# A change to a kernel

A Trainium2 kernel in Tile. Each change is traced through the code before it is run; then its result is given, and at the end why.

## The inputs

From the reference program:

~~~python
D_MODEL = 1024
BATCH = 1
SEQ = 256
DEPTH = 1
DA_HEADS = 8
DA_HEAD_DIM = 64
DA_V_DIM = 2 * DA_HEAD_DIM
DA_QK_W = DA_HEADS * 2 * DA_HEAD_DIM
DA_V_W = DA_HEADS * DA_V_DIM
Q_BLOCK = 128
DIL_PAIRS = ((128, 1), (512, 4), (2048, 16))
DIL_HEADS_PER_GROUP = 4
DIL_HEADS = DIL_HEADS_PER_GROUP * len(DIL_PAIRS)
DIL_HEAD_DIM = 64
DIL_W = DIL_HEADS * DIL_HEAD_DIM
DIL_OUT_W = DIL_HEADS_PER_GROUP * DIL_HEAD_DIM
N_BRANCH = 2
IN_COLS = 2 * DA_QK_W + DA_V_W + 3 * DIL_W + N_BRANCH * D_MODEL
ROPE_THETA = 500000.0
ROT_DIM = 16
D_FF = 2816
EPS = 1e-6
NEG = -1e30
N_META = 16
D_HY = 512
HY_GROUPS = 8
HY_SHORT = 3
HY_EMB = 33
HY_BANDS = (HY_EMB - 1) // 2
HY_FFN = 64
HY_TARGET = 1e-2
HY_DECAY_HI = 0.3
HY_DECAY_LO = 1.5
D_RG = 1024
RG_HEADS = 8
RG_HEAD_DIM = D_RG // RG_HEADS
RG_CONV = 4
RG_C = 8.0
PEER_HEADS = 8
N_KEYS = 128
N_EXPERTS = N_KEYS * N_KEYS
D_KEY = 256
D_HALF = D_KEY // 2
PEER_TOPK = 16
PEER_CHUNK = 16
D_IN = 3 * D_HY + 2 * D_RG + 2 * D_MODEL
def setup_inputs(seed=0):
    out = dict(first_inputs(seed))
    for name, value in second_inputs(seed + 1).items():
        if name != "x":
            out[name + "_2"] = value
    return out
def setup_inputs(seed=0):
    import zlib
    import numpy as np
    out = dict(_drawn_inputs(seed))
    spreads = {}
    factors = {'g_final_2': 8.287,
     'g_mix_2': 2.815,
     'b_gate_2': 7.675,
     'hy_conv_b_2': 2.895,
     'hy_b1_2': 2.889,
     'hy_freq_2': 8.0,
     'rg_gate_b_2': 27.47,
     'g_ffn_2': 30.728,
     'rg_conv_b_2': 6.03}
    for name, (base, spread) in spreads.items():
        noise = np.random.default_rng([zlib.crc32(name.encode()), seed]).standard_normal(out[name].shape)
        drawn = base * np.exp(spread * noise) if base else spread * noise
        out[name] = __import__('jax').numpy.asarray(drawn.astype(out[name].dtype))
    for name, factor in factors.items():
        out[name] = (out[name] * factor).astype(out[name].dtype)
    return out
~~~

## The kernel

This version passes the check below. Parts that the changes do not touch are left out, as marked.

~~~python
import math
from contextlib import ExitStack
from itertools import chain
import numpy as np
import concourse.bass as bass
from concourse import mybir
from concourse._compat import with_exitstack
F32 = mybir.dt.float32
F32R = mybir.dt.float32r
BF16 = mybir.dt.bfloat16
I32 = mybir.dt.int32
U32 = mybir.dt.uint32
AF = mybir.ActivationFunctionType
ALU = mybir.AluOpType
AX = mybir.AxisListType
PSUM = bass.MemoryType.PSUM
D = 1024
T = 256
META = 16
L = T + META
# ... lines 21 to 26 left out
SWAP = list(range(8, 16)) + list(range(8)) + list(range(16, 32))
HALVES = (slice(0, 512), slice(512, 1024))
FREE_ACC, FREE_MM = ("tr", "tr", "acc", "acc"), ("tr", "tr", "mm", "mm")
DA_SCALE = 0.125
LAM_INIT = 0.8 - 0.6 * math.exp(-0.3 * 0)
TC = ((0, 91), (91, 91), (182, 90))
NF = L + 1
FC = 91
RAW, NH, NL, AHEAD = 3, 4, 4, 4
MAGIC = 12582912.0
INV2PI = float(np.float32(1.0 / (2.0 * math.pi)))
TWO_PI = 2.0 * math.pi
PI_A = float(np.float32(6.28125))
PI_B = float(np.float32(TWO_PI - 6.28125))
PI_C = float(np.float32(TWO_PI - 6.28125 - float(np.float32(TWO_PI - 6.28125))))
PRE1, PREM, PRE2, MIX, FFN = range(5)
POST1, POSTM, POST2, FINAL = range(4)
def _col_blocks(w, nk, per):
    k, c = w.shape
    a = w.reshape(nk, 128, c // (128 * per), per, 128).transpose(2, 1, 3, 0, 4)
    return a.reshape(-1, 128, 1024)
def _row_blocks(w):
    return w.reshape(-1, 128, 1024)
def _ffn_stream(w_gu, w_down):
    gu = _col_blocks(w_gu, 8, 1)
    dn = _row_blocks(w_down)
    out = []
    for j in range(NFF):
        out += [gu[j], gu[NFF + j]]
        if 0 < j < NFF - 2:
# ... lines 57 to 63 stand in the diff
    w = a["w_in"][0]
# ... lines 65 to 81 stand in the diff
    w = a["w_in_2"][0]
    hy, rx, rg, gl = np.split(w, np.cumsum([1536, 1024, 1024]), axis=1)
    units += list(_col_blocks(rx, 8, 1))
    hyb = _col_blocks(hy, 8, 1)
    units += list(hyb[4:]) + list(hyb[:4])
    ho = _col_blocks(a["hy_out_2"][0], 4, 2)
    units += list(_col_blocks(gl, 8, 1)) + list(ho[:3])
    units += list(_col_blocks(rg, 8, 1)) + list(ho[3:]) + list(_col_blocks(a["rg_out_2"][0], 8, 1))
    units += list(_row_blocks(a["w_out_2"][0]))
    units += list(_col_blocks(a["peer_wq_2"][0], 8, 1))
    units = np.stack(units)
    u = a["peer_u_2"][0].reshape(128, 128, 8, 128).transpose(1, 3, 2, 0).reshape(128, 128, 1024)
    v = a["peer_v_2"][0].reshape(128, 128, 1024).transpose(1, 0, 2)
    v = np.concatenate([v[124:], v[:124]], axis=0)
    return units, np.ascontiguousarray(u), np.ascontiguousarray(v)
COLS = {}
def _columns(a):
    parts = []
    n = 0
    def put(name, x):
        nonlocal n
        COLS[name] = n
        n += x.shape[1]
        parts.append(x.astype(np.float32, copy=False))
    def chan(x):
        return np.ascontiguousarray(x.reshape(-1, 128).T)
    def pad(x):
        return np.concatenate([x, np.zeros((128 - x.shape[0], x.shape[1]), np.float32)], axis=0)
# ... lines 110 to 114 left out
    put("g_subln", a["g_subln"][0][:, None])
    put("g_pre", np.concatenate([chan(a[n]) for n in ("g_pre_ffn1", "g_pre_mix", "g_pre_ffn2", "g_mix_2",
                                                      "g_ffn_2")], axis=1))
    lam = np.stack([a["lambda_q1"][0], a["lambda_q2"][0], a["lambda_k1"][0], a["lambda_k2"][0]], axis=1)
# ... lines 119 to 126 left out
    mlp = np.stack([a["hy_b1_2"][0], a["hy_freq_2"][0, 0], a["hy_b2_2"][0], a["hy_freq_2"][0, 1]], axis=1)
    put("mlp", pad(mlp))
    return np.concatenate(parts, axis=1)
def _constants():
    import ml_dtypes
    c = {}
    c["ident"] = np.eye(128, dtype=np.float32)
# ... lines 134 to 136 left out
    for win, dil in ((128, 1), (512, 4), (2048, 16)):
        ok = ((q - k) % dil == 0) & (np.abs(q - k) <= win // 2)
        masks.append(np.where(ok, 0.0, NEG))
# ... lines 140 to 166 left out
    z = np.concatenate([tt, np.cos(bands * w), -np.sin(bands * w)], axis=-1).astype(np.float32)
    c["zT"] = np.ascontiguousarray(z.T)
    c["iota"] = np.broadcast_to(np.arange(128, dtype=np.float32), (128, 128)).copy()
    return c
def host_layout(a):
# ... lines 172 to 178 left out
    d["cols"] = _columns(a)
    d["hy_w1"] = a["hy_w1_2"][0]
    d["hy_w2"] = a["hy_w2_2"][0]
    d["hy_w3"] = np.concatenate([a["hy_w3_2"][0], a["hy_b3_2"]], axis=0)
# ... lines 183 to 187 left out
class Stream:
    def __init__(self, nc, pool, srcs):
# ... lines 190 to 193 left out
        self.pool_every = 0
    def load_to(self, n):
        while self.loaded < min(n, len(self.src)):
# ... lines 197 to 200 left out
    def split_to(self, n):
        nc = self.nc
        while self.done < min(n, len(self.src)):
            i = self.done
            self.load_to(i + 1)
            raw = self.raw.pop(i)
            h = self.pool.tile([128, 1024], F32R, tag="wh", name="wh", bufs=NH)
            lo = self.pool.tile([128, 1024], F32R, tag="wl", name="wl", bufs=NL)
            nc.scalar.copy(h, raw)
            eng = nc.gpsimd if self.pool_every and i % self.pool_every == 0 else nc.vector
            eng.tensor_tensor(lo, raw, h.bitcast(F32), op=ALU.subtract)
            self.out[i] = (h, lo)
            self.done += 1
            self.load_to(i + 1 + RAW)
    def next(self, ahead=AHEAD):
        i = self.used
        self.used += 1
        self.split_to(i + ahead)
        return self.out.pop(i)
class Pump:
    def __init__(self):
        self.active = []
    def add(self, gen):
        self.active.append(gen)
    def step(self):
        for g in list(self.active):
            try:
                next(g)
            except StopIteration:
                self.active.remove(g)
    def drain(self):
        while self.active:
            self.step()
@with_exitstack
def body(ctx, tc, a, o, upto=99):
    nc = tc.nc
    ctx.enter_context(tc.manual_schedule())
    P0 = ctx.enter_context(tc.tile_pool(name="p0", bufs=1))
    PS = ctx.enter_context(tc.tile_pool(name="ps", bufs=1, space=PSUM))
    ws = Stream(nc, P0, [a["ws"], a["us"], a["vs"]])
    pump = Pump()
    def psum(tag):
        return PS.tile([128, 512], F32, tag=tag, name=tag, bufs={"mm": 2, "acc": 3, "od": 1, "tr": 2}[tag])
    def accs():
        return [psum("acc"), psum("acc"), psum("acc"), psum("od")]
    def cols(name, i=0, n=1):
        k = COLS[name] + i
        return col_t[:, k:k + n]
# ... lines 249 to 252 left out
    def gemm_w(out, w, xs, nk=8, base=0):
        h, lo = w
        for n in range(nk):
            sl = slice((base + n) * 128, (base + n + 1) * 128)
            mm3(out, h[:, sl], lo[:, sl], xs[0][n], xs[1][n], n == 0, n == nk - 1)
    def gemm_pair(outs, xs, shared=False):
        ws_ = [ws.next(), ws.next(AHEAD - 1)]
        for low in range(2):
            for n, k in enumerate(KORD):
                sl = slice(k * 128, k * 128 + 128)
                for i in range(2):
                    h, lo = ws_[i]
                    if low:
                        nc.tensor.matmul(outs[i], lo[:, sl], xs[0][k], start=False,
                                         stop=n == 7 and not (shared and i == 0))
                    else:
                        nc.tensor.matmul(outs[i], h[:, sl], xs[0][k], start=n == 0 and not (shared and i), stop=False)
                        nc.tensor.matmul(outs[i], h[:, sl], xs[1][k], start=False, stop=False)
    def keep_busy(n, pt):
        for _ in range(n):
            nc.tensor.matmul(pt[:, :128], ident, ident, start=True, stop=True)
    def gemm_rows(acc, w, xh, xl, start, stop):
        h, lo = w
        for tt in range(2):
            ts_ = slice(tt * 128, tt * 128 + 128)
            for hf in range(2):
                cs = slice(hf * 512, hf * 512 + 512)
                mm3(acc[2 * tt + hf], xh[:, ts_], xl[:, ts_], h[:, cs], lo[:, cs], start, stop)
    def split(h, lo, src, eng=None):
        nc.scalar.copy(h, src)
        (eng or nc.vector).tensor_tensor(lo, src, h.bitcast(F32), op=ALU.subtract)
    xctx = ctx.enter_context(ExitStack())
    PX = xctx.enter_context(tc.tile_pool(name="px", bufs=1))
    ident = P0.tile([128, 128], F32, name="ident")
    col_t = P0.tile([128, a["cols"].shape[1]], F32, name="col_t")
# ... lines 288 to 291 left out
    for tt in range(2):
        for sl in HALVES:
            (nc.scalar if tt else nc.sync).dma_start(x[:, tt, sl], a["x"][tt * 128:tt * 128 + 128, sl])
    nc.gpsimd.dma_start(ident, a["ident"])
    ws.load_to(2)
    nc.sync.dma_start(col_t, a["cols"])
# ... lines 298 to 302 left out
    def gain(i, pool):
        g = pool.tile([128, D], F32, tag="gain", name="gain", bufs=1)
        nc.gpsimd.dma_start(g, a["gains"][i:i + 1, :].to_broadcast([128, D]))
        return g
    xs_all = ([hT[:, k, :] for k in range(8)], [lT[:, k, :] for k in range(8)])
    xs_x = ([hT[:, k, META:L] for k in range(8)], [lT[:, k, META:L] for k in range(8)])
# ... lines 309 to 312 left out
    def row_sum(pool, src, p=128):
        sq = pool.tile([128, D], F32, tag="junk", name="junk", bufs=1)
        r = pool.tile([128, 1], F32, tag="rstd", name="rstd", bufs=4)
        nc.scalar.activation(sq[:p], src, AF.Square, scale=1.0 / 32.0, accum_out=r[:p])
        return r[:p]
    def finish(acc, ops):
        for n, i in ((0, 0), (0, 1), (1, 0), (1, 1), (0, 2), (0, 3), (1, 2), (1, 3)):
            (h, lo), xh, xl = ops[n]
            ts_, cs = slice(i // 2 * 128, i // 2 * 128 + 128), slice(i % 2 * 512, i % 2 * 512 + 512)
            mm3(acc[i], xh[:, ts_], xl[:, ts_], h[:, cs], lo[:, cs], False, n == 1)
    class RowNorm:
        def __init__(self, pool, src, junk, factor=1.0):
            self.src, self.sq = src, junk
            self.k, self.eps = 1.0 / (32.0 * factor), EPS / (factor * factor)
            self.ss = pool.tile([128, 2], F32, tag="ssq2", name="ssq2", bufs=4)
            self.r = pool.tile([128, 1], F32, tag="rstd", name="rstd", bufs=4)
        def half(self, hf):
            nc.scalar.activation(self.sq, self.src(hf), AF.Square, scale=self.k, accum_out=self.ss[:, hf:hf + 1])
            if hf == 0:
                nc.gpsimd.tensor_scalar(self.ss[:, :1], self.ss[:, :1], self.eps, None, op0=ALU.add)
        def root(self):
            nc.gpsimd.tensor_tensor(self.r, self.ss[:, :1], self.ss[:, 1:2], op=ALU.add)
            nc.gpsimd.tensor_tensor(self.r, self.r, nhalf[:, :1], op=ALU.pow)
            return self.r
    def close(pool, acc, g, factor, gi, tags, early=lambda n: None, fills=(), rest=20):
        pts = [psum(t) for t in tags]
# ... lines 339 to 343 left out
        def gained(tt):
            for hf, sl in enumerate(HALVES):
                nc.vector.tensor_tensor(ys[tt][:, sl], acc[2 * tt + hf], g[:, sl], op=ALU.mult)
        def update(tt, r):
            for sl in HALVES:
                nc.vector.scalar_tensor_tensor(x[:, tt, sl], ys[tt][:, sl], r, x[:, tt, sl], op0=ALU.mult, op1=ALU.add)
        def added(tt):
            for hf, sl in enumerate(HALVES):
                nc.vector.tensor_tensor(x[:, tt, sl], acc[2 * tt + hf], x[:, tt, sl], op=ALU.add)
        def turn(tt, r, act):
            y = ys[tt]
            nc.vector.tensor_scalar(y[:, HALVES[0]], x[:, tt, HALVES[0]], r, None, op0=ALU.mult)
            if act:
                nc.scalar.activation(y[:, HALVES[1]], x[:, tt, HALVES[1]], AF.Copy, scale=r)
            else:
                nc.vector.tensor_scalar(y[:, HALVES[1]], x[:, tt, HALVES[1]], r, None, op0=ALU.mult)
            if tt == 0:
                outs.extend(fill() for fill in fills)
                keep_busy(8 if acc is None else 6 if g is None else rest, pts[0])
            for k in range(8):
                c = k % 2 * T + tt * 128
                nc.tensor.transpose(pts[k // 2][:, c:c + 128], y[:, k * 128:k * 128 + 128], ident)
# ... lines 366 to 388 left out
        r1 = nx[1].root()
        early(1)
        turn(1, r1, True)
        early(2)
        for k in KORD:
            c = k % 2 * T
            evac_norm(pts[k // 2][:, c:c + T], k, gi, META, T)
    def evac_norm(src, k, gi, c0, n):
        h, lo = hT[:, k, c0:c0 + n], lT[:, k, c0:c0 + n]
        g = cols("g_pre", gi * 8 + k)
        nc.scalar.activation(h, src, AF.Copy, scale=g)
        nc.vector.scalar_tensor_tensor(lo, src, g, h.bitcast(F32), op0=ALU.mult, op1=ALU.subtract)
    def norm_meta(pool, gi):
# ... lines 402 to 409 left out
        pt = psum("tr")
        for k in range(8):
            nc.tensor.transpose(pt[:, k * META:k * META + META], meta[:, k * 128:k * 128 + 128], ident[:META, :META])
# ... lines 413 to 417 left out
    def ffn(pool, gpost, gi, tags, fills, rest):
        acc = accs()
        hs = {}
        def down(j):
            ah, al = hs.pop(j)
            gemm_rows(acc, ws.next(), ah, al, j == 0, j == NFF - 1)
        for j in range(NFF):
            pt = psum("mm")
            if j:
                gemm_w(pt[:, :T], ws.next(), xs_x)
                gemm_w(pt[:, T:], ws.next(), xs_x)
            else:
                gemm_pair((pt[:, :T], pt[:, T:]), xs_x, True)
# ... lines 431 to 437 left out
            hs[j] = (ah, al)
            if 0 < j < NFF - 2:
                down(j - 1)
            pump.step()
        pump.drain()
        down(NFF - 3)
        finish(acc, [(ws.next(AHEAD - n), *hs.pop(j)) for n, j in enumerate((NFF - 2, NFF - 1))])
# ... lines 445 to 464 left out
    def filt_mlp(HP):
# ... lines 466 to 474 left out
        for n, (w, src) in enumerate(((w1, zT), (w2, hd[:64]))):
            pt = psum("tr")
            nc.tensor.matmul(pt[:64, :L], w, src, start=True, stop=True)
            yield
            nc.vector.tensor_scalar(hr, pt[:64, :L], cols("mlp", 2 * n)[:64], cols("mlp", 2 * n + 1)[:64],
# ... lines 480 to 484 left out
    def taps(i, tags):
        t0, n = TC[i]
        pts = [psum(t) for t in tags]
        for j in range(2):
            nc.tensor.matmul(pts[j][:n], hd[:, t0:t0 + n], w3[:, j * 512:j * 512 + 512], start=True, stop=True)
        return pts
    def taps_fill(i, tags):
        pts = taps(i, tags)
        def out():
            for j in range(2):
                nc.scalar.copy(kraw[:, i, j], pts[j][:91])
        return out
    mctx = ctx.enter_context(ExitStack())
    MC = mctx.enter_context(tc.tile_pool(name="mc", bufs=1))
# ... lines 499 to 501 left out
    ropeC = MC.tile([128, T], F32, name="ropeC")
# ... lines 503 to 506 left out
    nlam = MC.tile([128, 1], F32, name="nlam")
    def mixer_tables(FP):
        nc.gpsimd.dma_start(posi, a["pos"].to_broadcast([128, T]))
# ... lines 510 to 515 left out
        nc.vector.tensor_scalar(ang, ang, cols("inv"), None, op0=ALU.mult)
# ... lines 517 to 520 left out
        range_reduce(FP, ropeC, ang, math.pi / 2, [128, T])
        nc.scalar.activation(ropeS, ropeS, AF.Sin)
        nc.scalar.activation(ropeC, ropeC, AF.Sin)
        nc.vector.tensor_scalar(ropeS, ropeS, cols("sign"), None, op0=ALU.mult)
        yield
        nc.gpsimd.memset(ones, 1.0)
        nc.gpsimd.tensor_tensor(lprod, cols("lam", 0, 2)[:64], cols("lam", 2, 2)[:64], op=ALU.mult)
        yield
        lps = psum("tr")
        nc.tensor.matmul(lps[:, :2], ones, lprod, start=True, stop=True)
        yield
        nc.scalar.activation(lexp, lps[:, :2], AF.Exp)
        nc.vector.tensor_tensor(nlam, lexp[:, 1:2], lexp[:, 0:1], op=ALU.subtract)
        nc.vector.tensor_scalar(nlam, nlam, -LAM_INIT, None, op0=ALU.add)
    def first_splits(n):
        ws.pool_every = 1
        ws.split_to(n)
        ws.pool_every = 0
    with tc.tile_pool(name="ffn1", bufs=1) as FP:
        close(FP, None, None, 1.0, PRE1, FREE_ACC, first_splits)
        tables = mixer_tables(FP)
        next(tables)
        pump.add(chain(tables, filt_mlp(FP)))
        ffn(FP, gain(POST1, FP), PREM, FREE_MM, [lambda: taps_fill(0, ("acc", "acc"))], 10)
    if upto == 1:
        return dump()
    with tc.tile_pool(name="mix", bufs=1) as MP:
        va = MP.tile([128, 2, D], F32, tag="va", name="va")
        ov = MP.tile([128, 2, 8, 128], F32, name="ov")
        oaH = MP.tile([128, 8, T], F32R, name="oaH")
        oaL = MP.tile([128, 8, T], F32R, name="oaL")
        vz = MP.tile([128, 2, 12, 64], F32, name="vz")
        acc = accs()
        for n, k in enumerate(KORD):
            gemm_rows(acc, ws.next(), hT[:, k, META:L], lT[:, k, META:L], n == 0, n == 7)
        for tt in range(2):
            for hf in range(2):
                sl = slice(hf * 512, hf * 512 + 512)
                if hf:
                    nc.scalar.copy(va[:, tt, sl], acc[2 * tt + hf])
                else:
                    nc.vector.tensor_copy(va[:, tt, sl], acc[2 * tt + hf])
        preload(AF.Exp)
# ... lines 564 to 578 stand in the diff
            res.append(qr)
            yield
        def scores(qr, mask):
            out = [psum("acc") for _ in range(2)]
            if mask is not None:
                for c in range(2):
                    nc.tensor.matmul(out[c], identb, masks[:, mask].rearrange("p q t -> p (q t)"),
                                     start=True, stop=False)
            for qt in range(2):
                for c in range(2):
                    ps_ = slice(c * 64, c * 64 + 64)
# ... lines 590 to 602 stand in the diff
            for qt in range(2):
                for kc in range(2):
                    nc.tensor.transpose(v[:, kc, qt * 128:qt * 128 + 128],
                                        src[:, qt, kc * 128:kc * 128 + 128], ident)
            return v
        def diff_head(h, qk):
            res = []
            yield from rope_pair(qk, res)
# ... lines 611 to 627 stand in the diff
            aT = MP.tile([128, 2, T], F32, tag="aT", name="aT", bufs=2)
            nc.scalar.copy(aT, v)
            yield
            pv = psum("tr")
            for qt in range(2):
                for kc in range(2):
# ... lines 634 to 653 stand in the diff
            nc.gpsimd.tensor_tensor(sv, sv, nhalf, op=ALU.pow)
# ... lines 655 to 661 stand in the diff
            for i in range(4):
                pt = psum("tr")
                for j in range(2):
                    for qt in range(2):
                        n = (2 * j + qt) * 128
                        nc.tensor.transpose(pt[:, n:n + 128], ov[:, qt, 2 * i + j, :], ident)
                yield
                v = pt.rearrange("p (h t) -> p h t", h=2)
                hs, lo = oaH[:, 2 * i:2 * i + 2, :], oaL[:, 2 * i:2 * i + 2, :]
                nc.scalar.activation(hs, v, AF.Copy, scale=cols("g_subln"))
                nc.vector.scalar_tensor_tensor(lo, v, cols("g_subln"), hs.bitcast(F32), op0=ALU.mult,
# ... lines 673 to 679 stand in the diff
            pump.step()
# ... lines 681 to 697 stand in the diff
            nc.vector.tensor_tensor(m, m, ls[:, 2], op=ALU.add)
            nc.vector.reciprocal(m, m)
            yield
            nc.vector.tensor_tensor(mx, mx, m[:, None, :, :].to_broadcast([128, 3, 2, 2]), op=ALU.mult)
        def dil_scores(s, g, qk):
            res = []
            yield from rope_pair(qk, res)
            yield
            sc = scores(res[0], g)
            yield
# ... lines 708 to 717 stand in the diff
            wts = weights(mx, ls)
            next(wts)
            yield
            while s and lock[:1] != [2]:
                yield
            od = psum("od")
            part = MP.tile([128, 3, 2, 2, 64], F32, tag="part", name="part", bufs=2)
            vs, es = {}, {}
            def weigh(g0, g1):
                nc.vector.tensor_tensor(part[:, g0:g1], od[:, :(g1 - g0) * T].rearrange(
                    "p (g q c e) -> p g q c e", q=2, c=2, e=64),
                    mx[:, g0:g1, :, :, None].to_broadcast([128, g1 - g0, 2, 2, 64]), op=ALU.mult)
            for n in range(8):
                next(wts, None)
                if n == 6:
                    weigh(0, 2)
                    od = psum("acc")
                if 1 <= n <= 6:
                    es[n - 1] = MP.tile([128, 2, T], F32, tag="eT", name="eT", bufs=2)
                    nc.scalar.copy(es[n - 1], vs.pop(n - 1))
                if n < 6:
                    vs[n] = transpose4(e[:, n // 2, :, n % 2, :])
                if n >= 2:
                    gg, c = divmod(n - 2, 2)
                    eT = es.pop(n - 2)
                    for qt in range(2):
                        o0 = (gg % 2) * T + qt * 128 + c * 64
                        for kc in range(2):
                            nc.tensor.matmul(od[:, o0:o0 + 64], eT[:, kc, qt * 128:qt * 128 + 128],
                                             vz[:, kc, 4 * gg + 2 * s + c, :],
                                             start=n in (2, 6) and qt == 0 and kc == 0,
                                             stop=n in (5, 7) and qt == 1 and kc == 1)
# ... lines 750 to 757 stand in the diff
            for qt in range(2):
                nc.tensor.transpose(pt[:, qt * 128:qt * 128 + 128],
                                    part[:, 0, qt].rearrange("p c e -> p (c e)"), ident)
# ... lines 761 to 779 stand in the diff
            pump.step()
            qk_block(qk, 1)
            pump.add(dil_scores(s, g, qk))
            pump.step()
            if n == 2:
                pump.add(subln())
                for gg in range(3):
                    pt = psum("mm")
                    for kh in range(2):
                        h, lo = ws.next()
                        for tt in range(2):
                            for k in range(4):
                                kk = 4 * kh + k
                                tsl = slice(META + tt * 128, META + tt * 128 + 128)
                                mm3(pt[:, tt * T:tt * T + T], hT[:, kk, tsl], lT[:, kk, tsl],
                                    h[:, k * 256:k * 256 + 256], lo[:, k * 256:k * 256 + 256],
# ... lines 796 to 815 stand in the diff
            split(hT[:, c:c + 2, META:L], lT[:, c:c + 2, META:L], m)
        for b in range(4):
            if b % 2 == 0:
                w = ws.next()
            pt = psum("tr" if b % 2 else "mm")
            for j in range(2):
                gemm_w(pt[:, j * T:j * T + T], w, dxs, nk=2, base=2 * (2 * (b % 2) + j))
# ... lines 823 to 829 stand in the diff
        merge_out()
        acc = accs()
        g = gain(POSTM, MP)
        for k in range(6):
            gemm_rows(acc, ws.next(), hT[:, k, META:L], lT[:, k, META:L], k == 0, False)
        finish(acc, [(ws.next(AHEAD - n), hT[:, k, META:L], lT[:, k, META:L]) for n, k in enumerate((6, 7))])
        close(MP, acc, g, 1.0, PRE2, FREE_ACC, fills=[lambda: taps_fill(1, ("mm", "mm"))], rest=12)
    mctx.close()
    if upto == 2:
        return dump()
    hctx = ctx.enter_context(ExitStack())
    PH = hctx.enter_context(tc.tile_pool(name="ph", bufs=1))
    dft = PH.tile([91, 2, 3, NF], F32, name="dft")
    idft = PH.tile([91, 2, 3, T], F32, name="idft")
    spec = PH.tile([91, 2, 3, 512], F32, name="spec")
    nc.gpsimd.dma_start(dft, a["dft"])
    nc.gpsimd.dma_start(idft, a["idft"])
    cdec = PH.tile([128, 16], F32, name="cdec")
    ncd = PH.tile([128, 16], F32, name="ncd")
    def rg_decay():
        for _ in range(3):
            yield
        lam = cols("rg_lam", 0, 16)
        nc.vector.tensor_scalar(cdec, lam, -1.0, None, op0=ALU.mult)
        nc.vector.tensor_tensor(cdec, cdec, lam, op=ALU.min)
        nc.scalar.activation(cdec, cdec, AF.Exp)
# ... lines 856 to 863 left out
    def filt(HP):
# ... lines 865 to 872 left out
        kb = HP.tile([91, 512], F32, name="kb")
        for i, (t0, n) in enumerate(TC):
            if i < 2:
                src = [kraw[:n, i, j] for j in range(2)]
            else:
                src = [pt[:n] for pt in taps(i, ("tr", "tr"))]
            yield
            nc.vector.tensor_tensor(kf[:n], src[0], decay[:n, i], op=ALU.mult)
            nc.vector.tensor_tensor(kb[:n], src[1], decay[:n, i], op=ALU.mult)
            if i == 0:
                nc.vector.tensor_copy(kb[0:1], skip)
            nc.gpsimd.tensor_tensor(ks[:n, i], kf[:n], kb[:n], op=ALU.add)
            nc.gpsimd.tensor_tensor(kd[:n, i], kb[:n], kf[:n], op=ALU.subtract)
            yield
        def spectrum(part, f, tag):
            pt = psum(tag)
            for i, (t0, n) in enumerate(TC):
                nc.tensor.matmul(pt[:FC], dft[:n, part, i, f * FC:(f + 1) * FC], (ks, kd)[part][:n, i],
                                 start=i == 0, stop=i == 2)
            return lambda: nc.scalar.copy(spec[:, part, f], pt[:FC])
        for part in range(2):
            for f in range(3):
                if part and f == 2:
                    fills.append(lambda: spectrum(1, 2, "mm"))
                    return
                out = spectrum(part, f, "tr")
# ... lines 899 to 902 left out
    with tc.tile_pool(name="ffn2", bufs=1) as FP:
        pump.add(chain(rg_decay(), norm_meta(FP, MIX), filt(FP)))
# ... lines 905 to 908 left out
    with tc.tile_pool(name="b2", bufs=1) as BP:
# ... lines 910 to 916 left out
        def rg_taps(b, first):
            for d in range(2):
                out = xc[d][:, b, :]
                for j in ((0,) if first else (1, 2, 3)):
                    off = 3 - j if d == 0 else 3 + j
                    src = rxp[:, b, off:off + L]
                    w = cols("rg_w", (d * 4 + j) * 8 + b)
                    if first:
                        nc.gpsimd.tensor_scalar(out, src, w, cols("rg_b", d * 8 + b), op0=ALU.mult, op1=ALU.add)
                    else:
                        nc.vector.scalar_tensor_tensor(out, src, w, out, op0=ALU.mult, op1=ALU.add)
        def rg_conv():
            for b in range(9):
                while got["rx"] <= min(b, 7):
# ... lines 931 to 941 left out
        def gate_mm(d, gate_w, b):
            pts = []
            for g in range(2):
                pt = psum("od" if b % 2 and g else "acc")
                nc.tensor.matmul(pt[:, :L], gate_w[:, g * 8 + b, :], xc[d][:, b, :], start=True, stop=True)
                pts.append(pt)
            return pts
        def gate_out(d, pts, b):
            for g, dst in ((0, rr), (1, ii)):
                nc.scalar.activation(dst[:, b, :], pts[g][:, :L], AF.Sigmoid,
                                     bias=cols("gate_b", (d * 2 + g) * 8 + b))
        def rg_gates(d, gate_w):
            for b in range(8):
                while got["conv"] < min(b + 3, 8):
                    yield
                pts = gate_mm(d, gate_w, b)
                yield
                gate_out(d, pts, b)
        def rg_input(d, per):
            first = 0 if d == 0 else L - 1
            for b0 in range(0, 8, per):
                for b in range(b0, b0 + per):
                    c = d * 8 + b
                    nc.scalar.activation(aa[:, b, :], rr[:, b, :], AF.Exp, scale=ncd[:, c:c + 1])
                    nc.scalar.activation(rr[:, b, :], rr[:, b, :], AF.Tanh, scale=cdec[:, c:c + 1])
# ... lines 967 to 987 left out
        def gate_sigmoid(b):
            t = glg[b // 8][:, b % 8, :]
            nc.scalar.activation(t, t, AF.Sigmoid, bias=cols("b_gate", b))
        def rg_chain():
# ... lines 992 to 995 left out
            pts = {}
            for b in range(10):
                if b < 8:
                    rg_scan(0, b)
                if b >= 2:
                    gate_out(1, pts.pop(b - 2), b - 2)
                if 1 <= b < 9:
                    pts[b - 1] = gate_mm(1, gw, b - 1)
                got["sig"] = b < 9
                if b >= 2 and late:
                    gate_sigmoid(late.pop(0))
                yield
            yield from rg_input(1, 2)
            while late:
                gate_sigmoid(late.pop(0))
# ... lines 1011 to 1016 left out
        pump.add(rg_conv())
        pump.add(rg_chain())
        first = [psum("mm"), psum("mm")]
        gemm_pair([pt[:, :L] for pt in first], xs_all)
        for b in range(8):
            if b < 2:
                pt = first[b]
            else:
                pt = psum("mm")
                ws.pool_every = 2
                gemm_w(pt[:, :L], ws.next(), xs_all)
            nc.scalar.copy(rxp[:, b, 3:3 + L], pt[:, :L])
            pump.step()
# ... lines 1030 to 1037 left out
        def hyena():
            for i, (t0, n) in enumerate(TC):
                pt = psum("tr")
                for c in range(4):
                    nc.tensor.transpose(pt[:n, c * 128:c * 128 + 128], hu[:, 4 + c, t0:t0 + n], ident)
                yield
                nc.scalar.copy(vt[:n, i], pt[:n])
            yield
            for f in range(3):
                pts = []
                for part in range(2):
                    pt = psum("tr")
                    for i, (t0, n) in enumerate(TC):
                        nc.tensor.matmul(pt[:FC], dft[:n, part, i, f * FC:(f + 1) * FC], vt[:n, i],
                                         start=i == 0, stop=i == 2)
                    pts.append(pt)
# ... lines 1054 to 1056 left out
                nc.scalar.copy(us[:, 0], pts[0][:FC])
                nc.scalar.copy(us[:, 1], pts[1][:FC])
# ... lines 1059 to 1064 left out
                nc.vector.tensor_tensor(kd, kd, tmp[:, 1], op=ALU.subtract)
                yield
            for c in range(4):
                pt = psum("tr")
                for n in range(6):
                    part, f = divmod(n, 3)
                    nc.tensor.matmul(pt[:, :T], spec[:, part, f, c * 128:c * 128 + 128], idft[:, part, f],
# ... lines 1072 to 1077 left out
        for n in range(12):
            blk = 4 + n if n < 8 else n - 8
            pt = psum("mm")
            gemm_w(pt[:, :L], ws.next(), xs_all)
            t = hyp[n % 2]
            nc.scalar.copy(t[:, 1:1 + L], pt[:, :L])
            out = hu[:, n, :]
            for j in range(3):
                w = cols("hy_w", j * 12 + blk)
                if j == 0:
                    nc.vector.tensor_scalar(out, t[:, 0:L], w, cols("hy_b", blk), op0=ALU.mult, op1=ALU.add)
# ... lines 1089 to 1092 left out
            if n == 9:
                pump.add(hyena())
            pump.step()
        for b in range(16):
            if b % 8 == 0:
                glg.append(BP.tile([128, 8, T], F32, tag="rxp" if b else "glg", name=f"glg{b // 8}"))
            pt = psum("mm")
            gemm_w(pt[:, :T], ws.next(), xs_x)
            if got["sig"]:
                nc.scalar.activation(glg[b // 8][:, b % 8, :], pt[:, :T], AF.Sigmoid, bias=cols("b_gate", b))
            else:
                nc.scalar.copy(glg[b // 8][:, b % 8, :], pt[:, :T])
                late.append(b)
            if b >= 14:
                ws.split_to(ws.used + AHEAD)
            pump.step()
        while got["hy"] < 4:
            pump.step()
        ws.pool_every = 2
        while late[:1] and late[0] < 8:
            gate_sigmoid(late.pop(0))
        hxs = ([hyH[:, k, :] for k in range(4)], [hyL[:, k, :] for k in range(4)])
        th = BP.tile([128, 8, T], F32, tag="hu", name="th")
        def hy_out(i):
            pt = psum("mm")
            w = ws.next()
            for j in range(2):
                gemm_w(pt[:, j * T:j * T + T], w, hxs, nk=4, base=4 * j)
            nc.vector.tensor_tensor(th[:, 2 * i:2 * i + 2, :], pt.rearrange("p (a t) -> p a t", a=2),
                                    glg[0][:, 2 * i:2 * i + 2, :], op=ALU.mult)
        for i in range(3):
            hy_out(i)
            pump.step()
            pump.step()
        while not got["roots"]:
            pump.step()
# ... lines 1129 to 1131 left out
        for b in range(8):
            pt = psum("mm")
            gemm_w(pt[:, :T], ws.next(), xs_x)
            y = BP.tile([128, T], F32, tag="mg", name="yg", bufs=2)
            nc.scalar.activation(y, pt[:, :T], AF.Gelu_apprx_tanh)
            ys.append(y)
            pump.step()
            while ys and got["scan"] > b + 1 - len(ys):
                k, y = b + 1 - len(ys), ys.pop(0)
                nc.vector.tensor_tensor(y, y, xc[0][:, k, META:], op=ALU.mult)
                split(yrH[:, k, :], yrL[:, k, :], y)
        ws.pool_every = 0
        hy_out(3)
        merged = []
        def merge_out():
            c, m = merged.pop(0)
            split(hT[:, c, META:L], lT[:, c, META:L], m)
        rxs = ([yrH[:, k, :] for k in range(8)], [yrL[:, k, :] for k in range(8)])
        for c in range(8):
            pt = psum("mm")
            gemm_w(pt[:, :T], ws.next(), rxs)
# ... lines 1153 to 1155 left out
            merged.append((c, m))
# ... lines 1157 to 1160 left out
        for k in range(6):
            gemm_rows(acc, ws.next(), hT[:, k, META:L], lT[:, k, META:L], k == 0, False)
# ... lines 1163 to 1167 left out
    res = nc.dram_tensor("res", (T, D), F32, kind="Internal").ap()
# ... lines 1169 to 1177 left out
        pt = psum("mm")
# ... lines 1179 to 1188 left out
    with tc.tile_pool(name="route", bufs=1) as RP:
# ... lines 1190 to 1212 left out
        for b in range(16):
# ... lines 1214 to 1219 left out
            qb = RP.tile([128, T], F32, tag="qb", name="qb", bufs=3)
# ... lines 1221 to 1286 left out
        ws.pool_every = 0
    with tc.tile_pool(name="dense", bufs=1) as GP:
# ... lines 1289 to 1319 left out
        ws.pool_every = 4
# ... lines 1321 to 1343 left out
        for i in range(left // 2):
            experts_in(n_in[0] + i, lambda: paced(2 * i))
            paced(2 * i + 1)
            if i == left // 2 - 2:
                pump.drain()
# ... lines 1349 to 1391 left out
    data = host_layout({k: np.asarray(v) for k, v in inputs.items()})
# ... lines 1393 to 1401 left out
~~~

## The check

Each version is built for the chip and then run in the instruction-level simulator with its race detector on. The run must end, and the outputs must be finite and agree with the reference within bounds. A version can fail by a data race, a semaphore race, a deadlock, NaN or inf, wrong values, a read of memory that it has not written, or a refusal by the build. The simulator fills memory that was never written with NaN and refuses most reads of bytes that still belong to an earlier tile. Tile gives a tile its slot at its first write; tiles of one tag take their slots in the order in which the code first writes them, while other ready work may be reordered; a deadlock over slots is found when the kernel is built. The race detector takes semaphore waits and drains, with what follows from them, as order. Queue order serves between TensorE's matmuls and transposes, except in the row-tile case below; on another engine it does not order a compute instruction's write after an earlier compute instruction's read, whatever the distance. It also counts as data races, when nothing orders them, two engines on one PSUM bank and 32-partition quadrant, reads included; two matmuls from different row tiles of one tiling mode into one bank and quadrant; and two Pool instructions in which different Q7 cores both read or both write the same 16 partitions, the cores being counted from each operand's start partition. A wait on an engine's compute instruction covers its earlier compute instructions. Most reads of SBUF or PSUM bytes last written under another tensor's name are refused, padding included.

## Change 1, to the kernel above

~~~diff
--- before.py
+++ after.py
@@ -57,7 +57,6 @@
             out.append(dn[j - 1])
     out += dn[NFF - 3], dn[NFF - 2], dn[NFF - 1]
     return out
-GATES_A = 2
 MIX_ORDER = [(0, 0), (0, 1), (0, 2), (1, 0), (1, 1), (1, 2)]
 def _stream(a):
     units = _ffn_stream(a["w_gu1"][0], a["w_down1"][0])
@@ -65,17 +64,16 @@
     qa, ka, va, qd, kd, vd, ga, gb = np.split(w, np.cumsum([1024, 1024, 1024, 768, 768, 768, 1024]), axis=1)
     units += [_row_blocks(va)[k] for k in KORD]
     qb, kb = _col_blocks(qa, 8, 1), _col_blocks(ka, 8, 1)
+    gab, gbb = _col_blocks(ga, 8, 1), _col_blocks(gb, 8, 1)
     for h in range(8):
-        units += [qb[h], kb[h]]
+        units += [qb[h], kb[h], gab[h]]
     qb, kb = _col_blocks(qd, 8, 1), _col_blocks(kd, 8, 1)
     vb = vd.reshape(2, 4, 128, 3, 256).transpose(3, 0, 2, 1, 4).reshape(6, 128, 1024)
-    gab, gbb = _col_blocks(ga, 8, 1), _col_blocks(gb, 8, 1)
-    gates = [w for c in range(8) for w in (gab[c], gbb[c])]
     for n, (s, g) in enumerate(MIX_ORDER):
         units += [qb[2 * g + s], kb[2 * g + s]]
         if n == 2:
-            units += list(vb) + gates[:2 * GATES_A]
-    units += gates[2 * GATES_A:]
+            units += list(vb)
+    units += list(gbb)
     units += list(_col_blocks(a["w_proj_a"][0], 8, 1)) + list(_col_blocks(a["w_proj_b"][0], 2, 4))
     units += list(_row_blocks(a["w_out"][0]))
     units += _ffn_stream(a["w_gu2"][0], a["w_down2"][0])
@@ -564,15 +562,17 @@
         def qk_block(qk, i):
             pt = psum("mm")
             gemm_w(pt[:, :T], ws.next(), xs_x)
-            nc.scalar.copy(qk[:, i, :], pt[:, :T])
+            if i:
+                nc.scalar.copy(qk[:, i, :], pt[:, :T])
+            else:
+                nc.scalar.activation(qk[:, i, :], pt[:, :T], AF.Copy, scale=DA_SCALE)
         def qk_tile():
             return MP.tile([128, 2, T], F32, tag="qk", name="qk", bufs=3)
         def rope_pair(qk, res):
             sw = MP.tile([128, 2, T], F32, tag="sw", name="sw", bufs=2)
             yield
             nc.vector.stream_shuffle(sw, qk, SWAP)
-            nc.gpsimd.tensor_tensor(qk, qk, ropeC[:, None, :].to_broadcast([128, 2, T]), op=ALU.mult)
-            yield
+            nc.vector.tensor_tensor(qk, qk, ropeC[:, None, :].to_broadcast([128, 2, T]), op=ALU.mult)
             nc.vector.tensor_tensor(sw, sw, ropeS[:, None, :].to_broadcast([128, 2, T]), op=ALU.mult)
             qr = MP.tile([128, 2, T], F32, tag="qr", name="qr", bufs=3)
             nc.vector.tensor_tensor(qr, qk, sw, op=ALU.add)
@@ -590,13 +590,12 @@
                     nc.tensor.matmul(out[c][:, qt * T:qt * T + T], qr[ps_, 0, qt * 128:qt * 128 + 128],
                                      qr[ps_, 1, :], start=mask is None and qt == 0, stop=qt == 1)
             return [sc.rearrange("p (q t) -> p q t", q=2) for sc in out]
-        def exps(sc, e, mx, nb, ls):
+        def exps(sc, e, nm, ls):
             for c in range(2):
-                nc.vector.tensor_reduce(mx[:, :, c], sc[c], axis=AX.X, op=ALU.max)
-                nc.vector.tensor_scalar(nb[:, :, c], mx[:, :, c], -DA_SCALE, None, op0=ALU.mult)
+                nc.vector.tensor_reduce(nm[:, :, c], sc[c], axis=AX.X, op=ALU.max, negate=True)
                 for qt in range(2):
-                    nc.scalar.activation(e[:, qt, c, :], sc[c][:, qt, :], AF.Exp, bias=nb[:, qt, c:c + 1],
-                                         scale=DA_SCALE, accum_out=ls[:, qt, c:c + 1])
+                    nc.scalar.activation(e[:, qt, c, :], sc[c][:, qt, :], AF.Exp, bias=nm[:, qt, c:c + 1],
+                                         accum_out=ls[:, qt, c:c + 1])
         def transpose4(src):
             pt = psum("tr")
             v = pt.rearrange("p (k q) -> p k q", k=2)
@@ -611,17 +610,17 @@
             sc = scores(res[0], None)
             yield
             e = MP.tile([128, 2, 2, T], F32, tag="e", name="e", bufs=2)
-            mx = MP.tile([128, 2, 2], F32, tag="mx", name="mx", bufs=2)
-            nb = MP.tile([128, 2, 2], F32, tag="nb", name="nb", bufs=2)
-            ls = MP.tile([128, 2, 2], F32, tag="ls", name="ls", bufs=2)
-            exps(sc, e, mx, nb, ls)
-            yield
-            nc.vector.reciprocal(ls, ls)
-            nc.vector.tensor_scalar(nb[:, :, 1], ls[:, :, 1], nlam, None, op0=ALU.mult)
+            nm = MP.tile([128, 2, 2], F32, tag="mx", name="nm", bufs=2)
+            ls = MP.tile([128, 2, 2], F32, tag="ls", name="ls", bufs=4)
+            exps(sc, e, nm, ls)
+            yield
+            r1 = MP.tile([128, 2], F32, tag="nb", name="r1", bufs=2)
+            nc.vector.reciprocal(r1, ls[:, :, 1])
+            nc.vector.scalar_tensor_tensor(r1, r1, nlam, ls[:, :, 0], op0=ALU.mult, op1=ALU.mult)
             for qt in range(2):
-                nc.scalar.activation(e[:, qt, 1, :], e[:, qt, 1, :], AF.Copy, scale=nb[:, qt, 1:2])
-                nc.vector.scalar_tensor_tensor(e[:, qt, 0, :], e[:, qt, 0, :], ls[:, qt, 0:1],
-                                               e[:, qt, 1, :], op0=ALU.mult, op1=ALU.add)
+                nc.vector.scalar_tensor_tensor(e[:, qt, 0, :], e[:, qt, 1, :], r1[:, qt:qt + 1], e[:, qt, 0, :],
+                                               op0=ALU.mult, op1=ALU.add)
+            nc.vector.reciprocal(ls[:, :, 0], ls[:, :, 0])
             yield
             v = transpose4(e[:, :, 0, :])
             yield
@@ -634,20 +633,22 @@
                     nc.tensor.matmul(pv[:, qt * 128:qt * 128 + 128], aT[:, kc, qt * 128:qt * 128 + 128],
                                      va[:, kc, h * 128:h * 128 + 128], start=kc == 0, stop=kc == 1)
             yield
-            nc.vector.tensor_copy(ov[:, :, h, :], pv[:, :T].rearrange("p (q e) -> p q e", q=2))
+            for qt in range(2):
+                nc.scalar.activation(ov[:, qt, h, :], pv[:, qt * 128:qt * 128 + 128], AF.Copy, scale=ls[:, qt, 0:1])
             heads_done.append(h)
-        heads_done = []
+        heads_done, squares = [], []
         lock = []
         def subln():
             while len(heads_done) < 8:
                 yield
-            sq = MP.tile([128, 2, 8, 128], F32, tag="big", name="sq", bufs=1)
+            sq = MP.tile([128, 2, 8, 128], F32, tag="va", name="sq")
             ss = MP.tile([128, 2, 8], F32, name="ss")
             for c in range(4):
                 sl = (slice(None), c // 2, slice(4 * (c % 2), 4 * (c % 2) + 4))
-                nc.gpsimd.tensor_tensor(sq[sl], ov[sl], ov[sl], op=ALU.mult)
+                nc.scalar.activation(sq[sl], ov[sl], AF.Square)
                 yield
                 nc.vector.tensor_reduce(ss[sl], sq[sl], axis=AX.X, op=ALU.add)
+            squares.append(True)
             sv = ss.rearrange("p q h -> p (q h)")
             k = 1.0 / ((1.0 - LAM_INIT) ** 2)
             nc.gpsimd.tensor_scalar(sv, sv, k / 128.0, k * EPS, op0=ALU.mult, op1=ALU.add)
@@ -655,7 +656,7 @@
             yield
             for c in range(4):
                 sl = (slice(None), c // 2, slice(4 * (c % 2), 4 * (c % 2) + 4))
-                nc.gpsimd.tensor_tensor(ov[sl], ov[sl], ss[sl][:, :, None].to_broadcast([128, 4, 128]), op=ALU.mult)
+                nc.vector.tensor_tensor(ov[sl], ov[sl], ss[sl][:, :, None].to_broadcast([128, 4, 128]), op=ALU.mult)
                 yield
             while lock[:1] != [0]:
                 yield
@@ -673,7 +674,12 @@
                                                op1=ALU.subtract)
                 yield
             lock[:] = [2]
-        ws.pool_every = 2
+        sg = [MP.tile([128, 8, T], F32, tag="big", name="sg_a")]
+        def gate_block(i, c):
+            pt = psum("mm")
+            gemm_w(pt[:, :T], ws.next(), xs_x)
+            nc.scalar.copy(sg[i][:, c, :], pt[:, :T])
+            pump.step()
         for h in range(8):
             qk = qk_tile()
             qk_block(qk, 0)
@@ -681,17 +687,17 @@
             qk_block(qk, 1)
             pump.add(diff_head(h, qk))
             pump.step()
-        ws.pool_every = 0
+            gate_block(0, h)
         odH = MP.tile([128, 2, T], F32R, name="odH")
         odL = MP.tile([128, 2, T], F32R, name="odL")
         dl = {}
         def weights(mx, ls):
             m = MP.tile([128, 2, 2], F32, tag="md", name="md", bufs=2)
-            nc.vector.tensor_tensor(m, mx[:, 0], mx[:, 1], op=ALU.max)
-            nc.vector.tensor_tensor(m, m, mx[:, 2], op=ALU.max)
-            nc.vector.tensor_tensor(mx, mx, m[:, None, :, :].to_broadcast([128, 3, 2, 2]), op=ALU.subtract)
-            yield
-            nc.scalar.activation(mx, mx, AF.Exp, scale=DA_SCALE)
+            nc.vector.tensor_tensor(m, mx[:, 0], mx[:, 1], op=ALU.min)
+            nc.vector.tensor_tensor(m, m, mx[:, 2], op=ALU.min)
+            nc.vector.tensor_tensor(mx, m[:, None, :, :].to_broadcast([128, 3, 2, 2]), mx, op=ALU.subtract)
+            yield
+            nc.scalar.activation(mx, mx, AF.Exp)
             nc.vector.tensor_tensor(ls, ls, mx, op=ALU.mult)
             yield
             nc.vector.tensor_tensor(m, ls[:, 0], ls[:, 1], op=ALU.add)
@@ -708,10 +714,9 @@
             if g == 0:
                 dl[s] = (MP.tile([128, 3, 2, 2, T], F32, tag="big2", name="ed", bufs=1),
                          MP.tile([128, 3, 2, 2], F32, tag="mxd", name="mxd", bufs=2),
-                         MP.tile([128, 3, 2, 2], F32, tag="nbd", name="nbd", bufs=2),
                          MP.tile([128, 3, 2, 2], F32, tag="lsd", name="lsd", bufs=2))
-            e, mx, nb, ls = dl[s]
-            exps(sc, e[:, g], mx[:, g], nb[:, g], ls[:, g])
+            e, mx, ls = dl[s]
+            exps(sc, e[:, g], mx[:, g], ls[:, g])
             if g < 2:
                 return
             yield
@@ -750,8 +755,8 @@
                 yield
             weigh(2, 3)
             pa = part[:, 0]
-            nc.gpsimd.tensor_tensor(pa, pa, part[:, 1], op=ALU.add)
-            nc.gpsimd.tensor_tensor(pa, pa, part[:, 2], op=ALU.add)
+            nc.vector.tensor_tensor(pa, pa, part[:, 1], op=ALU.add)
+            nc.vector.tensor_tensor(pa, pa, part[:, 2], op=ALU.add)
             yield
             yield
             pt = psum("tr")
@@ -761,19 +766,6 @@
             yield
             lock[:] = [s]
             split(odH[:, s, :], odL[:, s, :], pt[:, :T])
-        sg = []
-        def gate_blocks(c0, c1):
-            if not sg:
-                sg.extend(MP.tile([128, 8, T], F32, tag=t, name=f"sg_{t}") for t in ("va", "big"))
-            for c in range(c0, c1):
-                for i in range(2):
-                    pt = psum("mm")
-                    gemm_w(pt[:, :T], ws.next(), xs_x)
-                    if i:
-                        nc.scalar.copy(sg[i][:, c, :], pt[:, :T])
-                    else:
-                        nc.vector.tensor_copy(sg[i][:, c, :], pt[:, :T])
-                    pump.step()
         for n, (s, g) in enumerate(MIX_ORDER):
             qk = qk_tile()
             qk_block(qk, 0)
@@ -796,20 +788,21 @@
                                     kk == 0 and tt == 0, kk == 7 and tt == 1)
                         pump.step()
                     nc.scalar.copy(vz[:, :, 4 * gg:4 * gg + 4, :], pt.rearrange("p (t h e) -> p t h e", t=2, h=4))
-                gate_blocks(0, GATES_A)
-        gate_blocks(GATES_A, 8)
+        while not squares:
+            pump.step()
+        sg.append(MP.tile([128, 8, T], F32, tag="va", name="sg_b"))
+        for c in range(8):
+            gate_block(1, c)
         nc.scalar.activation(sg[0], sg[0], AF.Sigmoid)
         nc.scalar.activation(sg[1], sg[1], AF.Sigmoid)
         oxs = ([oaH[:, k, :] for k in range(8)], [oaL[:, k, :] for k in range(8)])
         dxs = ([odH[:, k, :] for k in range(2)], [odL[:, k, :] for k in range(2)])
-        ws.pool_every = 2
         for c in range(8):
             pt = psum("mm")
             gemm_w(pt[:, :T], ws.next(), oxs)
             nc.vector.tensor_tensor(sg[0][:, c, :], pt[:, :T], sg[0][:, c, :], op=ALU.mult)
             pump.step()
         pump.drain()
-        ws.pool_every = 0
         merged = []
         def merge_out():
             c, m = merged.pop(0)
@@ -823,7 +816,7 @@
             c = 2 * b
             m = MP.tile([128, 2, T], F32, tag="xn", name="mg", bufs=2)
             nc.vector.tensor_tensor(m, pt.rearrange("p (a t) -> p a t", a=2), sg[1][:, c:c + 2, :], op=ALU.mult)
-            nc.gpsimd.tensor_tensor(m, m, sg[0][:, c:c + 2, :], op=ALU.add)
+            nc.vector.tensor_tensor(m, m, sg[0][:, c:c + 2, :], op=ALU.add)
             merged.append((c, m))
             if b:
                 merge_out()
~~~

### Trace

1. The hunks in order.
 - Stream: `GATES_A` goes; `gab[h]` follows each `qb[h], kb[h]`; `gbb` follows the six dilated pairs.
 - `qk_block`: block 0 is evacuated by ScalarE with scale 0.125. `rope_pair`: the first multiply moves to VectorE and one `yield` goes.
 - `exps`: a negated max in `nm` serves as bias; `mx`/`nb` go.
 - `diff_head`: normalisation moves to the PV evacuation; `ls` gets 4 buffers, and `r1` takes tag "nb".
 - `subln`: `sq` moves to tag "va", squares go to ScalarE, the multiply to VectorE, and a `squares` flag is set.
 - `gate_block(0, h)` writes `sg_a` (tag "big") inside the head loop; `pool_every` settings go.
 - `weights`: min replaces max; `nbd` goes; the `pa` adds move to VectorE.
 - `gate_blocks` goes; after the mix loop come `while not squares`, `sg_b` (tag "va") and eight `gate_block(1, c)`. The last merge add moves to VectorE.

2. Does the stream match its consumers? Per head the code takes `qk_block`, `qk_block`, `gate_block`, which is q, k, ga. Each n takes q, k; n = 2 also takes six `vb` units; then eight gb units, then `w_proj_a`. There are 16 gate units before and after. The order agrees.

3. Is the arithmetic kept? Rope is linear, so scaling q by 0.125 scales the scores; the mask of -1e30 stays hugely negative. `nm` holds -max if `negate=True` negates the result, and then `m` = min(nm) is minus the group maximum and `m - nm` is at most 0. The Trainium skill does not say what the flag does, so that reading rests on its use as a bias. In `diff_head`, e0 + e1·nlam·l1/l2, later times 1/l1, equals the old expression. `r1` is computed before `ls[:, :, 0]` is inverted. Values close.

4. Head schedule. `pump.step()` now runs three times per head: A after block 0, B after the add, C in `gate_block`. The stages of a head are: s1 rope entry, s2 rope, s3 scores, s4 exps, s5 r1, s6 transpose, s7 aT, s8 PV, s9 `ov`. Head h has s1 at B_h, s4 at B_{h+1}, s9 at A_{h+3}. `ls` lives from s4 to s9, so two are live against 4 slots. `e` lives s4 to s6 with 2 slots. "tr" holds the transpose from A to B and PV from C to the next A, at most two in order. The slots suffice.

5. Tag "va": va, then `sq`, then `sg_b`, each 8192 bytes per partition. Head 7 has s1 at B_7, s2 at C_7. The mix loop steps twice per n, called A'n and B'n: s3 at A'0, s8 at B'2. At n = 2 six more steps C1..C6 come from `for gg in range(3)` × `for kh in range(2)`. Head 7 reaches s9 at C1, and `subln`, later in the list, starts at C1. Its first write of `sq` follows va's last read. The reduces end and `squares.append(True)` runs at C5, so `while not squares` makes no step and `sg_b` follows `sq`. This closes.

6. Tag "big2", one buffer: does s = 1 write `ed` before s = 0 is done? The generator for n = 2 runs s1 at B'2, s2 at C1, the bare `yield` at C2, scores at C3, exps at C4, `next(wts)` at C5, and its inner n = 0 at C6. Then inner n = 1 at A'3, 2 at B'3, 3 at A'4, 4 at B'4, 5 at A'5. The last `transpose4(e...)` is inner n = 5. The generator for n = 3 starts at B'3, ropes at A'4, scores at A'5 and reaches exps at B'5. The write comes one step after the last read. No slot cycle there. The third "acc" taken at inner n = 6 (B'5) is beside two score banks, which fits 3.

7. When are `oaH`/`oaL` complete? Name the steps of the eight `gate_block(1, c)` calls G1..G8. The s = 0 generator continues: inner n = 6 at B'5, inner n = 7 at G1, `weigh(2, 3)` and the `pa` adds at G2, the second bare `yield` at G3, transposes at G4, `lock[:] = [s]` with s = 0 at G5.
 `subln` sits at `while lock[:1] != [0]` by then. It was added after that generator, so it leaves the loop at G5 itself. Each i costs two steps: transposes, `yield`, then the evacuation into `oaH[:, 2 * i:2 * i + 2, :]` and `oaL`, `yield`. So i = 0 is evacuated at G6, i = 1 at G8, i = 2 would need a tenth step and i = 3 a twelfth.

8. What reads those tiles next? After G8 come the two sigmoids, then
 `oxs = ([oaH[:, k, :] for k in range(8)], [oaL[:, k, :] for k in range(8)])`
 and at c = 0 `gemm_w(pt[:, :T], ws.next(), oxs)` before the first `pump.step()` of that loop. `gemm_w` runs n = 0..7 over all eight k. At that point only k = 0..3 have been written; k = 4..7 come from i = 2 and 3. Does any loop wait for `subln`? `while not squares` waits for the squares only, and `pump.drain()` stands after the c loop. Nothing holds the read back.

9. Does the same count explain the version before? There, rope had three steps, so the s = 0 generator reached inner n = 0 one step later, on the first step of `gate_blocks(0, GATES_A)`, which gave four. Inner n = 3 fell on the fourth, inner n = 7 on B'4, the adds on A'5, transposes on G1, the lock on G2, and i = 3 was evacuated on G9. `gate_blocks(GATES_A, 8)` gave 6 × 2 = 12 steps, so all was written before the read. The change removes those four early steps and four of the twelve, and gains one from the `yield`. The counting method agrees with the passing code, and the slack of three becomes a shortfall of four.

10. Could Tile's dependency tracking mend this? It follows accesses in the order the code issues them. The matmul on `oaH[:, 4, :]` is issued before any write to those bytes, so only the later write is made to wait for the read. `oaH` already has its slot from i = 0, so no slot wait stops the read either. No tile other than `oaH` legally owns these bytes: they are never written, or were left by an earlier pool's tile.

11. Remaining places. The moved VectorE ops take SBUF operands; the moved ScalarE ops read PSUM or SBUF and write SBUF in fp32, which is allowed. The PV scale is a `[128, 1]` operand, as ACTIVATE takes. The `pa` and merge adds keep their operands and order. `pool_every` stays 0 after `first_splits`, so those splits go to VectorE.

12. Weighing: steps 7 and 8 follow from Python issue order and hold on every schedule. A refused `negate` flag is only a remote possibility. The forecast is that the first `w_proj_a` block reads `oaH`/`oaL` at k = 4 before `subln` has written it, and the simulator refuses that read.

Verdict before the run: it reads memory that it has not written, or goes out of bounds (chance of passing: 4 in 100).

### Result

The version read memory that it had not written, or went out of bounds.

~~~text
RuntimeError: Attempt to read data for sbuf tensor oaH_2273 (id: 352) accessed memory that's potentially conflicting with
  - ah_2051 (line 433, id: 321)
  - ah_2120 (line 433, id: 331)
~~~

## Trying a fix

Steps 7 and 8 found it. `oaH_2273` in the message is the tile they name; `ah_2051` and `ah_2120` are the earlier owners step 10 allows for. A repair must step the pump until `subln` sets `lock[:] = [2]`, just before `oxs`, the first reader.

~~~diff
--- before.py
+++ after.py
@@ -796,4 +796,6 @@
         nc.scalar.activation(sg[0], sg[0], AF.Sigmoid)
         nc.scalar.activation(sg[1], sg[1], AF.Sigmoid)
+        while lock[:1] != [2]:
+            pump.step()
         oxs = ([oaH[:, k, :] for k in range(8)], [oaL[:, k, :] for k in range(8)])
         dxs = ([odH[:, k, :] for k in range(2)], [odL[:, k, :] for k in range(2)])
~~~

After G8 the lock is `[0]`; five more steps evacuate i = 2 and i = 3 and set `[2]`. The s = 1 generator only starts its inner loop on that step, so the loop cannot miss `[2]` before `[1]` replaces it. No tile or weight unit is added, and the "tr" and "acc" orders stay. The negated maximum was accepted by the build, but a wrong value or race elsewhere could still have been hidden by the first fault. Chance of passing: 88 in 100.

The patched version passed the check.

The run confirms that nothing else in the change failed the check; the patched version was not run on a chip. The patch cures the fault: all eight k are written before `gemm_w` reads them. The five pump steps are now issued with no matmul of the main loop between them. The repair need not wait for the lock, as the try has it: four more steps already evacuate i = 3, and the fifth only sets `[2]`. So pumping twice in four of the `gate_block(1, c)` rounds should also serve (not run). `oxs` is not itself "the first reader": it only lists the slices, and the first read is in `gemm_w(pt[:, :T], ws.next(), oxs)`.

## Why change 1 failed

The rule comes from the check: for most reads, bytes must be written under a tile's own name before they are read. Tile orders accesses as the code issues them, so it cannot supply a write that is issued later. Before the change, the four early and twelve late gate steps protected the read. On a chip the matmul would consume stale SBUF bytes, so the output would be wrong (not run).

The trace in hindsight. Steps 7 and 8 decided it, and recounted they hold, as does step 9's slack of three turned into a shortfall of four (eight steps lost, one gained). Step 10's "left by an earlier pool's tile" is what the message names. Step 3 took the meaning of `negate=True` from its use. The failing run did not test the values; the patched version keeps those lines and agrees with the reference within bounds. That shows that the values close, but it does not settle the sign: short of overflow or underflow, any shift in `nm` cancels between `e` and `ls`, and in `weights` through `m - nm`. Step 11's "`pool_every` stays 0 after `first_splits`" holds only up to the "b2" part, because that part sets `ws.pool_every = 2`; the splits that the change moves are not affected. The trace named no second fault, and the run of the patched version showed none.

To carry over. When a change removes or moves pump steps between generators, count the steps from the producer's last gate to the consumer that reads every slice, and check that either that count or an explicit wait covers the final write, not merely an earlier milestone such as `squares`.
